# A change to a kernel

A Trainium2 kernel in Tile. Each change is traced through the code before it is run; then its result is given, and at the end why.

## The inputs

From the reference program:

~~~python
D_MODEL = 1024
BATCH = 1
SEQ = 1024
DEPTH = 2
GRID_W = 64
CTX_LEN = 256
N_EVEN = (DEPTH + 1) // 2
N_ODD = DEPTH // 2
LRU_W = D_MODEL // 2
LRU_HEADS = 8
LRU_HD = LRU_W // LRU_HEADS
LRU_C = 8.0
CONV_W = 4
CONV_LEFT = 2
FFT_W = D_MODEL - LRU_W
FFT_GROUPS = 8
FFT_GD = FFT_W // FFT_GROUPS
AB_IN = 2 * LRU_W + FFT_W
NA_HEADS = 16
NA_HD = D_MODEL // NA_HEADS
NA_KH = 8
NA_KW = 16
FFN_HIDDEN = -(-8 * D_MODEL // (3 * 256)) * 256
EPS = 1e-6
kernel_name = 'hybrid_rglru_fnet_natten_dit_block'
_drawn_inputs = setup_inputs
def setup_inputs(seed: int = 0) -> dict:
    key = jax.random.key(seed)
    ks = jax.random.split(key, 25)
    D, F = D_MODEL, FFN_HIDDEN
    u = jax.random.uniform(ks[20], (N_EVEN, 2, LRU_W), jnp.float32, minval=0.9, maxval=0.999)
    a0 = u ** (1.0 / LRU_C)
    return {
        'x': _normal(ks[0], (BATCH, SEQ, D), 1.0),
        'c': _normal(ks[1], (BATCH, D), 1.0),
        'ctx': _normal(ks[2], (BATCH, CTX_LEN, D), 1.0),
        'c_ctx': _normal(ks[3], (D,), 1.0),
        'w_mod': _normal(ks[4], (DEPTH, D, 6 * D), 0.5 * D ** -0.5),
        'b_mod': _normal(ks[5], (DEPTH, 6 * D), 0.02),
        'g_pre_mix': 1.0 + _normal(ks[6], (DEPTH, D), 0.02),
        'g_post_mix': 1.0 + _normal(ks[7], (DEPTH, D), 0.02),
        'g_pre_ffn': 1.0 + _normal(ks[8], (DEPTH, D), 0.02),
        'g_post_ffn': 1.0 + _normal(ks[9], (DEPTH, D), 0.02),
        'w_ffn_gate': _normal(ks[10], (DEPTH, D, F), D ** -0.5),
        'w_ffn_up': _normal(ks[11], (DEPTH, D, F), D ** -0.5),
        'w_ffn_down': _normal(ks[12], (DEPTH, F, D), F ** -0.5),
        'w_in_ab': _normal(ks[13], (N_EVEN, D, AB_IN), D ** -0.5),
        'conv_w': _normal(ks[14], (N_EVEN, CONV_W, LRU_W), CONV_W ** -0.5),
        'conv_b': _normal(ks[15], (N_EVEN, LRU_W), 0.02),
        'lru_w_a': _normal(ks[16], (N_EVEN, 2, LRU_HEADS, LRU_HD, LRU_HD), LRU_HD ** -0.5),
        'lru_b_a': _normal(ks[17], (N_EVEN, 2, LRU_W), 0.02),
        'lru_w_i': _normal(ks[18], (N_EVEN, 2, LRU_HEADS, LRU_HD, LRU_HD), LRU_HD ** -0.5),
        'lru_b_i': _normal(ks[19], (N_EVEN, 2, LRU_W), 0.02),
        'lru_lam': jnp.log(a0) - jnp.log1p(-a0),
        'w_out_ab': _normal(ks[21], (N_EVEN, LRU_W + FFT_W, D), (LRU_W + FFT_W) ** -0.5),
        'w_qkv_na': _normal(ks[22], (N_ODD, D, 3 * D), D ** -0.5),
        'rpb_na': _normal(ks[23], (N_ODD, NA_HEADS, 2 * NA_KH - 1, 2 * NA_KW - 1), 0.1),
        'w_out_na': _normal(ks[24], (N_ODD, D, D), D ** -0.5),
    }
def setup_inputs(seed=0):
    import zlib
    import numpy as np
    out = dict(_drawn_inputs(seed))
    spreads = {}
    factors = {'g_pre_mix': 6.827,
     'g_post_mix': 6.564,
     'g_pre_ffn': 5.192,
     'g_post_ffn': 7.08,
     'lru_b_a': 8.0,
     'lru_b_i': 8.0,
     'rpb_na': 8.0}
    for name, (base, spread) in spreads.items():
        noise = np.random.default_rng([zlib.crc32(name.encode()), seed]).standard_normal(out[name].shape)
        drawn = base * np.exp(spread * noise) if base else spread * noise
        out[name] = __import__('jax').numpy.asarray(drawn.astype(out[name].dtype))
    for name, factor in factors.items():
        out[name] = (out[name] * factor).astype(out[name].dtype)
    return out
~~~

## The kernel

This version passes the check below. Parts that the changes do not touch are left out, as marked.

~~~python
from contextlib import ExitStack
import numpy as np
import concourse.bass as bass
import concourse.tile as tile
from concourse import mybir
F32 = mybir.dt.float32
F32R = mybir.dt.float32r
BF16 = mybir.dt.bfloat16
AF = mybir.ActivationFunctionType
ALU = mybir.AluOpType
PSUM = bass.MemoryType.PSUM
DRAM = bass.MemoryType.DRAM
P = 128
D = 1024
T = 1024
L = 256
TT = T + L
KD = D // P
NF = 22
HEADS = 16
EPS = 1e-6
NEG = -1e30
SEQ = 'C1o N1o S0 D4 R0e R0o T2e H2e L2e T2o H2o L2o E0e E0o C0e N0e V3 A3'
PREP = 1
# ... lines 25 to 31 stand in the diff
DUS = (1, 2, 2, 1)
DU = 1
# ... lines 34 to 39 stand in the diff
MD = (2, 2)
NS = 10
NX = 4
DWD = 6
DX = (4, 1, 1)
KD1 = 2
KM = 0
DM = 0
PB = 1
# ... lines 49 to 51 left out
TS = 26
SBUF0, SBUF1 = 1, 2
BLOCKS = ((0, 1, 2, 3), (4, 5, 6, 7))
CTX = (-2, -1)
class Ahead:
    def __init__(self, loads, depth, ready=None):
        self.loads, self.depth, self.ready, self.got, self.at, self.done = list(loads), depth, ready, [], 0, 0
    def take(self):
        self.at += 1
        return self[self.at - 1]
    def __getitem__(self, i):
        if self.ready is None:
            self.load(i + self.depth + 1)
        else:
            self.load(i + 1)
            self.finish(i + self.ready + 1)
            self.load(i + self.depth + 1)
        return self.got[i]
    def load(self, n):
        while len(self.got) < min(n, len(self.loads)):
            self.got.append(self.loads[len(self.got)]())
    def run(self, n):
        for i in range(self.at, self.at + n):
            self[i]
        self.finish()
    def finish(self, n=None):
        n = len(self.got) if n is None else min(n, len(self.got))
        while self.done < n:
# ... lines 80 to 90 stand in the diff
        ps = kern.t(kern.pp, [P, 512], F32, "g")
        for q, x in enumerate(xs):
            kern.nc.tensor.transpose(ps[:, q * P:(q + 1) * P], x[:, k * P:(k + 1) * P], kern.ident)
        return ps
    def vectors(self, k):
        return self.kern.G[self.l][self.i][:, 0, k:k + 1], self.kern.mt[self.l][:, 3 * self.i, 0, k:k + 1]
    def modulated(self, ps, k, *dsts):
        scale, bias = self.vectors(k)
        for dst in dsts:
            self.kern.nc.scalar.activation(dst, ps, AF.Identity, bias=bias, scale=scale)
    def first(self, rows):
        for k in range(4):
            self.first_of(rows, k)
    def first_of(self, rows, k):
        kern = self.kern
        nc = kern.nc
        xs = [rows[m] for m in range(4)]
        r = kern.row()
# ... lines 109 to 111 left out
        scale, bias = self.vectors(k)
        u = self.unit("B11", k)
        nc.scalar.activation(c11, ps, AF.Copy, scale=scale)
        self.modulated(ps, k, u[:, 0])
        nc.vector.scalar_tensor_tensor(u[:, 1], c11, bias, u[:, 0].bitcast(F32), op0=ALU.add, op1=ALU.subtract)
        self.modulated(self.turned(xs, k + 4), k + 4, b21)
        u = self.unit("B21", k)
        kern.split(b21, u[:, 0], u[:, 1], "dve")
    def second(self, rows):
        kern = self.kern
        xs = [rows[m] for m in range(4, 8)]
        dve, pool = kern.nc.vector.tensor_tensor, kern.nc.gpsimd.tensor_tensor
        sub = ALU.subtract
        for k in range(4):
            r = self.row()
            b12, b22 = r[:, :512], r[:, 512:]
            u = self.unit("B22", k)
            self.modulated(self.turned(xs, k + 4), k + 4, b22, u[:, 0])
            dve(u[:, 1], b22, u[:, 0].bitcast(F32), op=sub)
            ps = self.turned(xs, k)
            self.modulated(ps, k, b12)
            c11, b21 = self.kept[k]
            r1, r2, r3, r4 = (kern.t(kern.yp, [P, 512], F32, "y", bufs=kern.ny) for _ in range(4))
            kern.nc.vector.scalar_tensor_tensor(r1, ps, self.vectors(k)[0], c11, op0=ALU.mult, op1=sub)
            pool(r3, b22, b12, op=sub)
            dve(r2, b22, r1, op=sub)
            pool(r4, b21, r2, op=sub)
            for n, r, e in (("T1", r1, dve), ("T2", r2, dve), ("T3", r3, pool), ("T4", r4, dve)):
                u = self.unit(n, k)
                kern.nc.scalar.activation(u[:, 0], r, AF.Copy)
                e(u[:, 1], r, u[:, 0].bitcast(F32), op=sub)
class Weights:
    def __init__(self, kern, l, cx):
        self.kern, self.l, self.at, self.extra = kern, l, 0 if cx else 512, None
    def tile(self, tag, n, dt=F32R):
        return self.kern.t(self.kern.uw, [P, 2, n], dt, tag)
    def load(self, f):
        kern = self.kern
        self.f = f
        pool = self.extra if f % 2 and self.extra else kern.uw
        self.raw = [kern.t(pool if n in EX else kern.uw, [P, 1024], F32, n) for n in ("rg", "ru")]
        for i in range(2):
            kern.nc.sync.dma_start(out=self.raw[i], in_=kern.a["w_gu"][self.l, f, i])
    def sums(self):
        rg, ru = self.raw
# ... lines 157 to 164 left out
        u = self.tile("ga", 1024)
        self.kern.split(self.raw[0], u[:, 0], u[:, 1])
        self.ga = u
# ... lines 168 to 172 left out
    def up(self):
        u, b = self.tile("up", 1024), self.at
# ... lines 175 to 177 left out
class Pairs(Weights):
    def load(self, j):
        kern = self.kern
        self.raw = [kern.t(kern.uw, [P, 1024], F32, n) for n in ("rg", "ru")]
        for i in range(2):
            kern.nc.sync.dma_start(out=self.raw[i], in_=kern.a["w_qk"][8 * i + j])
class PostNorm:
    def __init__(self, kern, ms, gains, src, store, fast=False):
        self.kern, self.ms, self.gains, self.src, self.put, self.fast = kern, ms, gains, src, store, fast
        self.ys, self.sss, self.xs = {}, {}, {}
    def load(self, tiles):
        for i in tiles:
            m = self.ms[i]
            x = self.xs[i] = self.kern.xrow(m)
            self.kern.nc.sync.dma_start(out=x, in_=self.src(m))
    def done(self, i, half, c, y=None):
        kern = self.kern
# ... lines 195 to 206 left out
        st = kern.t(kern.small, [P, 1], F32, "ss", bufs=8)
        nc.gpsimd.tensor_tensor(st, ss[:, 0:1], ss[:, 1:2], op=ALU.add)
        r = kern.rstd_of(st)
        x1, x2 = (x[:, 512 * h:512 * h + 512] for h in (1 - half, half))
# ... lines 211 to 213 left out
        add.tensor_tensor(x2, x2, y, op=ALU.add)
        self.put(m, x)
class Keep:
    def __init__(self, done):
        self.done = done
    def load(self, tiles):
        pass
class Kernel:
    def __init__(self, ctx, tc, a, out, dbg=None, stage=99):
        self.ctx, self.tc, self.nc, self.a, self.out = ctx, tc, tc.nc, a, out
        self.dbg = dbg or {}
        self.stage = stage
        self.uid = 0
        self.spl = []
    def pool(self, name, bufs=1, space=None, side=None, stack=None):
        kw = dict(name=name, bufs=bufs)
        if space is not None:
            kw["space"] = space
        if side is not None:
            kw["side"] = side
        if space is not DRAM:
            kw["reuse_waits"] = "tile"
        return (stack or self.ctx).enter_context(self.tc.tile_pool(**kw))
    def t(self, pool, shape, dt=F32, tag=None, bufs=None):
        self.uid += 1
        kw = {"name": f"{tag}_{self.uid}", "tag": tag}
        if bufs is not None:
            kw["bufs"] = bufs
        return pool.tile(list(shape), dt, **kw)
    def open_w(self):
        st = self.w_stack = ExitStack()
        self.wraw = self.pool("wraw", bufs=2, side="right", stack=st)
        self.wsp = self.pool("wsp", bufs=2, side="right", stack=st)
    def unit(self):
        return self.t(self.units, [P, 2, 512], F32R, "u")
    def raw(self):
        return self.t(self.raws, [P, 512], F32, "r")
    def row(self):
        return self.unit().bitcast(F32).rearrange("p q n -> p (q n)")
# ... lines 253 to 255 left out
    def split(self, src, hi, lo, eng="act"):
        nc = self.nc
        i = nc.scalar.activation(hi, src, AF.Copy) if eng == "act" else nc.vector.tensor_copy(hi, src)
        j = nc.vector.tensor_tensor(lo, src, hi.bitcast(F32), op=ALU.subtract)
        self.spl.append((i, j))
    def before(self, first, then):
        info = mybir.DependencyInfo(mybir.DependencyClass.NoSync, mybir.DependencyReason.DATA)
        self.tc.add_manual_dep(then.ins, first.ins.name, info, reason="issue order")
# ... lines 264 to 269 left out
    def wload(self, src, unit=None):
        raw = self.raw()
        self.nc.sync.dma_start(out=raw, in_=src)
        return lambda: self.halves(raw, unit)
    def halves(self, raw, unit=None):
# ... lines 275 to 292 left out
        self.mraw = self.pool("mraw", bufs=n, side="left", stack=self.mraw_stack)
    def setup(self):
        nc, a = self.nc, self.a
        self.t(self.pool("even", side="right"), [P, 8], F32, "even")
        cp = self.const = self.pool("const", side="left")
# ... lines 298 to 323 left out
        self.x2 = {m: self.t(self.dram, [P, D], F32, f"x2_{m}") for m in range(-2, 8)}
# ... lines 325 to 333 left out
        st = {}
# ... lines 335 to 347 left out
        st = {"acc": {}}
# ... lines 349 to 374 left out
    def mod_finish(self, l, g, ps, pp, tag):
        nc, a = self.nc, self.a
        bias = self.t(self.mraw, [P, 512], F32, "mraw")
        nc.sync.dma_start(out=bias, in_=a["bmod"][l, g])
        mr = self.t(self.modp, [P, 512], F32, f"mg{max(g, 1)}")
        nc.vector.tensor_tensor(mr, ps, bias, op=ALU.add)
# ... lines 381 to 383 left out
        src = tp.rearrange("p s (v kk r) -> p v kk s r", v=2, kk=2)
# ... lines 385 to 424 left out
    def mixer(self):
# ... lines 426 to 445 left out
        def unit(k, s):
            _, n, ms, w = segs[s]
            ps = self.t(tp, [P, 512], F32, "t")
            for i, m in enumerate(ms):
                nc.tensor.transpose(ps[:, i * P:(i + 1) * P], xt[m][:, k * P:(k + 1) * P], self.ident)
            u = hT[k, s]
            self.modulate_split(ps, 0, 0, k, ((0, n, w),), (hfp, "hf"), u[:, 0], u[:, 1])
        def quarter(q):
            st = {}
            def step(r):
# ... lines 456 to 459 left out
                for j in range(4):
                    k = 4 * r + j
                    raw = self.t(mrp, [P, 512], F32, "mraw")
                    src = a["w_mod"][0, k * P:(k + 1) * P, 0:2048].rearrange("p (v c) -> p v c", v=2)
# ... lines 464 to 466 left out
            def finish():
# ... lines 468 to 472 left out
                src = pt.rearrange("p (v i) (w r) -> p v i w r", v=2, w=2)
# ... lines 474 to 495 left out
        early = {i: [self.t(z0p, [P, 512], F32, "z", bufs=4) for _ in range(2)] for i in first}
# ... lines 497 to 623 left out
        def lru_unit(ct, d):
# ... lines 625 to 629 left out
            rg = self.t(lp, [P, TT], F32, "gt0")
# ... lines 631 to 680 left out
        mods = [f for g in (1, 2) for f in self.mod_steps(0, g, tp, "t")]
# ... lines 682 to 805 left out
    def tok_block(self, ntile, nk, act, post, mid=None, fillers=(), start=0, every=1, order=None, apart=0, then=None):
        us = Ahead([lambda k=k, half=half: act(k, half) for half in range(2) for k in range(nk)], self.du)
        def mm(ps, i, j, w):
            u = us[j][i // 4]
            c = slice(i % 4 * P, i % 4 * P + P)
            k = j % nk
            self.mm3(ps, (u[:, 0, c], u[:, 1, c]), (w[:, 0], w[:, 1]), k == 0, k == nk - 1)
        for half in range(2):
# ... lines 814 to 841 left out
    def out_proj0(self, store, mid_last, cxp, then):
# ... lines 843 to 845 left out
        def wload(bi, half, k):
            c = slice(512 * half, 512 * half + 512)
            if k < 4:
                return self.wload(a["w_out0"][k * P:(k + 1) * P, c])
            j = k - 4
            if bi and half:
                if j < 3:
                    last[j] = self.t(self.uw, [P, (1, 1, 2)[j], 2, 512], F32, ("rg", "ru", "ga")[j])
                r = last[min(j, 2)][:, j // 3]
            else:
                r = self.unit().bitcast(F32)
            ra, rb = r[:, 0], r[:, 1]
            nc.sync.dma_start(out=ra, in_=a["w_outf"][0, j * P:(j + 1) * P, c])
            nc.sync.dma_start(out=rb, in_=a["w_outf"][1, j * P:(j + 1) * P, c])
            nc.vector.scalar_tensor_tensor(ra, rb, self.fsgw[:, j:j + 1], ra, op0=ALU.mult, op1=ALU.add)
            return lambda: self.halves(ra, bi and half and (lambda: self.t(self.uw, [P, 2, 512], F32R, f"s{k - 3}")))
        self.ws = Ahead([lambda b=b, half=half, k=k: wload(b, half, k) for b in range(2) for half in range(2) for k in range(8)], DW, DS[0])
        for bi, ms in enumerate((BLOCKS[0], BLOCKS[1] + CTX)):
            units = {}
            def act(k, half):
                if k in units:
                    return units[k]
                y = self.y0[k]
                u = self.unit()
                src = y[:, L:TT].rearrange("p (r c) -> p c r", c=64)[:, 8 * ms[0]:8 * ms[0] + 32, :]
                dst = [u[:, q].rearrange("p (c r) -> p c r", r=16) for q in range(2)]
                self.split(src, dst[0], dst[1])
                units[k] = [u]
                if bi:
                    c = self.t(cxp, [P, 2, L], F32R, f"cx{k}")
                    self.split(y[:, :L], c[:, 0], c[:, 1])
                    units[k].append(c)
                return units[k]
            def src(m):
                return a["ctx"][(m + 2) * P:(m + 3) * P, :] if m < 0 else a["xcm"][m * P:(m + 1) * P, :]
            def mid():
                self.ws.finish()
                self.ystack.close()
                self.open_u()
                xc = self.t(self.uw, [P, 2, 1024], F32R, "up").bitcast(F32)
                self.xrow = lambda m: self.row() if m >= 0 else xc[:, m + 2]
                mid_last()
            post = PostNorm(self, ms, gg, src, store, FAST)
            self.tok_block(len(ms), 8, act, post, bi and mid or None, order=bi and (4, 5, 0, 1, 2, 3), apart=8, then=bi and then)
    def open_u(self):
        self.u_stack = ExitStack()
        self.uw = self.pool("uw", side="left", stack=self.u_stack)
        for n in "rg up s2 s3 s1 s4 ga ru".split():
            k = {"rg": 1024, "ru": 1024, "up": 2048, "ga": 2048}.get(n, 1024)
            self.t(self.uw, [P, k], F32, n)
    def open_main(self):
        st = self.main_stack = ExitStack()
        self.pp = self.pool("ps_main", bufs=4, space=PSUM, stack=st)
        self.u2 = ExitStack()
        self.units = self.pool("units", bufs=NU, side="right", stack=self.u2)
    def open_y(self, nx=0, side="left", ny=4):
        self.ny = ny
        st = self.y_stack = ExitStack()
        self.yp = self.pool("y", side=side, stack=st)
        if nx:
            xp = self.pool("x", bufs=nx, side=side, stack=st)
            self.xrow = lambda m: self.t(xp, [P, D], F32, "x")
        else:
            self.xrow = lambda m: self.row()
    def load_scale(self, ms, src):
        xs = {}
        for m in ms:
            x = xs[m] = self.row()
            self.nc.sync.dma_start(out=x, in_=src(m))
            self.norm_scale(x, x)
        return xs
    def turn_steps(self, tb, rows, src, cx, cp):
        nc = self.nc
        def load(ms):
            rows.update(self.load_scale(ms, src))
        def turn(k):
            ps = self.t(self.pp, [P, 512], F32, "g")
            for z, m in enumerate(CTX):
                nc.tensor.transpose(ps[:, z * P:(z + 1) * P], rows[m][:, k * P:(k + 1) * P], self.ident)
            u = self.t(cp, [P, 2, L], F32R, f"cx{k}")
            self.modulate_split(ps, 1, 0, k, ((0, L, 1),), None, u[:, 0], u[:, 1])
            cx.append(u)
        return ([lambda: load(BLOCKS[0])] + [lambda k=k: tb.first_of(rows, k) for k in range(4)]
                + [lambda: load(CTX)] + [lambda k=k: turn(k) for k in range(KD)])
    def ffn_up(self, l, W, T, hd, cx=None, fillers=()):
        nc, pp = self.nc, self.pp
        st = ExitStack()
        tp = self.pool("ut", side="left", stack=st)
        if not cx:
            W.extra = self.pool("ux", side="left", stack=st)
        add, sub = ALU.add, ALU.subtract
# ... lines 937 to 945 left out
        def plain(w1, w2):
            ps = self.t(pp, [P, 512], F32, "d")
            for k in range(KD):
                u, at = W.u[w2 if k // 4 else w1]
                c = slice(at + k % 4 * P, at + k % 4 * P + P)
                self.mm3(ps[:, :L], (u[:, 0, c], u[:, 1, c]), (cx[k][:, 0], cx[k][:, 1]), k == 0, k == KD - 1)
            return ps[:, :L]
        late = lambda: None
        for f in range(NF):
            def keep(n, h, f=f):
                if cx:
# ... lines 957 to 960 left out
            more = f + 1 < NF
            if more:
                W.load(f + 1)
            p1 = self.t(tp, [P, 512], F32, "p1", bufs=PB if cx else 2)
            ha = self.t(tp, [P, 512], F32, "ha", bufs=PB if cx else 2)
            hb = self.t(tp, [P, 512], F32, "hb", bufs=1 if cx else 2)
            ua, ub = (self.t(tp, [P, 512], F32, n) for n in ("ua", "ub"))
            ps = prod("A11", "B11", "d")
            nc.scalar.activation(p1, ps, AF.Copy)
            ps = prod("A12", "B21", "d")
            dve(ha, ps, p1, op=add)
            late()
            nc.scalar.activation(ha, ha, AF.Silu)
            if cx:
                pg = plain("A11", "A12")
                hc = self.t(tp, [P, L], F32, "hc", bufs=2)
                nc.scalar.activation(hc, pg, AF.Silu)
# ... lines 978 to 982 left out
            p5 = prod("S1", "T1", "d")
            dve(ub, p5, ub, op=add)
# ... lines 985 to 988 left out
            dve(ua, ps, p1, op=add)
# ... lines 990 to 992 left out
            dve(hb, p5, ua, op=add)
            pool(hb, hb, ub, op=ALU.mult)
            if cx or f % 2:
# ... lines 996 to 1000 left out
            if not cx:
                if f % 2:
                    ha0, s3 = even
                    dve(s3, hb, s3, op=sub)
                    keep("S2", s3)
                    dve(ha0, s3, ha0, op=add)
# ... lines 1007 to 1009 left out
                def late(f=f, ha=ha, hb=hb, ub=ub, keep=keep):
                    if f % 2:
                        dve(ub, ha, s3, op=sub)
# ... lines 1013 to 1016 left out
            if cx:
                pu = plain("A21", "A22")
                dve(hc, pu, hc, op=ALU.mult)
                nc.sync.dma_start(out=hd[NF // 2 + f // 4][:, f % 4 * L:f % 4 * L + L], in_=hc)
            if more:
                W.up()
            if fillers:
                fillers.pop(0)()
        late()
        st.close()
    def ffn_down(self, l, blocks, hd, src, store, gg, fillers=((), ()), start=(0, 0), every=(1, 1), between=None):
        def load(b, i):
            h = self.unit().bitcast(F32)
            self.nc.sync.dma_start(out=h, in_=hd[i][:, :, 512 * b:512 * b + 512])
            return h
        def loadc(i):
            h = self.row()
            n = min(4, NF - 4 * i) * L
            self.nc.sync.dma_start(out=h[:, :n], in_=hd[NF // 2 + i][:, :n])
            return h
        h = Ahead([lambda b=b, i=i: load(b, i) for b in range(2) for i in range(NF // 2)], DH)
        hc = Ahead([lambda i=i: loadc(i) for i in range((NF + 3) // 4)], 1)
        for b, ms in enumerate(blocks):
            if b and between:
                between()
            def act(k, half, b=b, ms=ms):
                u = [self.unit()]
                with self.tc.issue_after(self.last[0].ins) if b + half + k == 0 else ExitStack():
                    self.split(h[NF // 2 * b + k // 2][:, k % 2], u[0][:, 0], u[0][:, 1])
                if len(ms) > 4:
                    u.append(self.unit())
# ... lines 1048 to 1054 stand in the diff
        wp = self.pool("wd", side="right", stack=st)
        up = self.pool("sp", bufs=NS, side="left", stack=st)
        cp = self.pool("c", side="left", stack=st)
        xp = self.pool("x", bufs=NX, side="left", stack=st)
        add, sub = ALU.add, ALU.subtract
        pool, dve = nc.gpsimd.tensor_tensor, nc.vector.tensor_tensor
        self.xrow = lambda m: self.t(xp, [P, D], F32, "x")
        unit, self.unit = self.unit, lambda: self.t(up, [P, 2, 512], F32R, "u")
        K = NF // 2
        w = {}
        def wload(r, c, k):
            u = w[r, c, k] = self.t(wp, [P, 512], F32, f"w{r}{c}{k}")
            o = (2 * k + r) * P
            nc.sync.dma_start(out=u, in_=self.a["w_down"][l, o:o + P, 512 * c:512 * c + 512])
# ... lines 1069 to 1072 left out
        def ahead(n):
            p, k = divmod(n, K)
            need = (n + 1, K + 2 * k + 2, 3 * K + k + 1)[p] if p < 3 else 4 * K
            while loads and 4 * K - len(loads) < need + DWD:
                wload(*loads.pop(0))
# ... lines 1078 to 1082 left out
        def wsplit(n):
            p, k = divmod(n, K)
            _, r, c = prods[p]
            return self.halves(w[r, c, k])
        xs = Ahead([lambda n=n: xload(n) for n in range(7 * K)], DX[0], DX[1])
        ws = Ahead([lambda n=n: wsplit(n) for n in range(7 * K)], DX[2])
        with self.tc.high_priority(HP):
            ahead(0)
            xs.load(DX[0])
            if HS:
                self.spl = []
                xs.finish(HS)
                ws.load(HS)
# ... lines 1096 to 1098 left out
        p1, c11, p5, u4 = ([self.t(cp, [P, 512], F32, f"{n}{i}") for i in range(4)] for n in ("p1", "c11", "p5", "u4"))
        gg = []
        posts = [PostNorm(self, ms, gg, src, store, True) for ms in BLOCKS]
        def combine(p, i, ps):
            if p == 0:
                nc.scalar.activation(p1[i], ps, AF.Copy)
            elif p == 1:
                dve(c11[i], ps, p1[i], op=add)
                posts[0].done(i, 0, c11[i], c11[i])
            elif p == 2:
                nc.scalar.activation(p5[i], ps, AF.Copy)
            elif p == 3:
                dve(p1[i], ps, p1[i], op=add)
                dve(u4[i], p1[i], p5[i], op=add)
# ... lines 1113 to 1115 left out
            elif p == 5:
                dve(p1[i], ps, p1[i], op=add)
                dve(p5[i], p1[i], p5[i], op=add)
                posts[1].done(i, 1, p5[i], p5[i])
            else:
                dve(p1[i], ps, p1[i], op=add)
                posts[1].done(i, 0, p1[i])
        def mm(ps, i, u, v, k):
            c = slice(i * P, i * P + P)
            self.mm3(ps, (u[:, 0, c], u[:, 1, c]), (v[:, 0], v[:, 1]), k == 0, k == K - 1)
        for p in range(7):
            ps = [self.t(pp, [P, 512], F32, "dg"[p % 2]) for _ in range(4)]
            n0 = p * K
            apart = KD1 if p == 6 else KM
            if p in (4, 6):
                posts[p // 6].load(range(4))
            kept = []
            for k in range(K):
                ahead(n0 + k)
                if n0 + k == 2:
                    gg.append(self.gain_rows(l, 2, 0, cp, pp, "g"))
                u, v = xs.take(), ws.take()
# ... lines 1138 to 1140 left out
                if k < K - apart:
                    for i in range(4):
                        mm(ps[i], i, u, v, k)
                else:
                    kept.append((u, v))
            for i in range(4):
                for z, (u, v) in enumerate(kept):
                    mm(ps[i], i, u, v, K - apart + z)
                combine(p, i, ps[i])
        st.close()
        self.unit = unit
    def value_loads(self, unit, s1):
# ... lines 1153 to 1155 left out
        def src(r, c, k):
            return w[(4 * r + k) * P:(4 * r + k + 1) * P, 2048 + 512 * c:2560 + 512 * c]
        def raw(r, c, k):
            u = self.raw()
            self.nc.sync.dma_start(out=u, in_=src(r, c, k))
            return u
        def later(u):
            return lambda: self.halves(u, unit)
        def sum1(k):
            a, b = raw(0, 1, k), raw(1, 1, k)
            pool(s1(k), a, b, op=add)
            return later(s1(k))
        def sum2(k):
            a = raw(0, 0, k)
            pool(s1(k), s1(k), a, op=sub)
            return later(s1(k))
        def sum4(k):
            a = raw(1, 0, k)
            pool(a, a, s1(k), op=sub)
            return later(a)
        def sum3(k):
# ... lines 1177 to 1190 stand in the diff
            v = c.rearrange("p (z c) -> p z c", c=64)
            nc.scalar.activation(hi, v, AF.Copy)
            nc.vector.tensor_tensor(lo, v, hi.bitcast(F32), op=ALU.subtract)
            nc.sync.dma_start(out=self.vd[:, m + 2, half].rearrange("p z c -> p (z c)"),
                              in_=u.bitcast(F32).rearrange("p z c -> p (z c)"))
        def mm(ps, u, w, start, stop):
            for i, p in enumerate(ps):
                c = slice(i * P, i * P + P)
                self.mm3(p, (u[:, 0, c], u[:, 1, c]), (w[:, 0], w[:, 1]), start, stop)
# ... lines 1200 to 1205 stand in the diff
                w = self.ws.take()
                mm(d, tb.u[("B11", "B21")[r], k], w, k == 0, k == 3)
                mm(g, cx[4 * r + k], w, r == 0 and k == 0, r == 1 and k == 3)
# ... lines 1209 to 1226 stand in the diff
                mm(ps, tb.u[name, k], self.ws.take(), k == 0, k == 3)
            return enumerate(ps)
        pool = nc.gpsimd.tensor_tensor
        for i, ps in product("g", "T1"):
            nc.scalar.activation(p5[i], ps, AF.Copy)
        u4 = [self.t(vp, [P, 512], F32, "y", bufs=self.ny) for _ in range(4)]
        for i, ps in product("d", "T2"):
            dve(p1[i], ps, p1[i], op=add)
            pool(u4[i], p1[i], p5[i], op=add)
        for i, ps in product("g", "B22"):
            dve(u4[i], ps, u4[i], op=add)
            put(4 + i, 0, u4[i])
        for i, ps in product("d", "T3"):
            dve(p1[i], ps, p1[i], op=add)
            pool(p5[i], p1[i], p5[i], op=add)
            put(4 + i, 1, p5[i])
        for i, ps in product("g", "T4"):
            dve(p1[i], ps, p1[i], op=add)
            put(i, 1, p1[i])
    def queries_and_keys(self, W, T, cx):
        nc, pp = self.nc, self.pp
        st = ExitStack()
        tp = self.pool("qt", side="left", stack=st)
        add = ALU.add
        pool, dve = nc.gpsimd.tensor_tensor, nc.vector.tensor_tensor
        def put(c, scale, dst):
            n = c.shape[-1]
            u = self.t(tp, [P, 2, 512], F32R, "qo", bufs=2)
            nc.scalar.activation(u[:, 0, :n], c, AF.Copy, scale=scale)
            nc.vector.scalar_tensor_tensor(u[:, 1, :n], c, scale, u[:, 0, :n].bitcast(F32), op0=ALU.mult, op1=ALU.subtract)
            nc.sync.dma_start(out=dst, in_=u[:, :, :n].bitcast(F32))
# ... lines 1258 to 1265 left out
        for j in range(8):
            q, kt = self.qd[j], self.kd[j]
            more = j < 7
            if more:
                W.load(j + 1)
            p1, ha, hb, ua, ub = (self.t(tp, [P, 512], F32, n) for n in ("p1", "ha", "hb", "ua", "ub"))
            ps = prod("A11", "B11", "d")
            nc.scalar.activation(p1, ps, AF.Copy)
            ps = prod("A12", "B21", "d")
            dve(ha, ps, p1, op=add)
            put(ha, 0.125, q[:, :, 0:512])
# ... lines 1277 to 1281 left out
            p5 = prod("S1", "T1", "d")
            dve(ub, p5, ub, op=add)
# ... lines 1284 to 1287 left out
            dve(ua, ps, p1, op=add)
            pool(ub, ub, ua, op=add)
            put(ub, 0.125, q[:, :, 512:])
            dve(ua, p7, ua, op=add)
            dve(hb, p5, ua, op=add)
            put(hb, 1.0, kt[:, :, L + 512:])
            ps = prod("A22", "T4", "g")
            dve(ua, ps, ua, op=add)
            put(ua, 1.0, kt[:, :, L:L + 512])
            ps = self.t(pp, [P, 512], F32, "d")
            for k in range(KD):
                u, at = W.u["A22" if k // 4 else "A21"]
                c = slice(at + k % 4 * P, at + k % 4 * P + P)
                self.mm3(ps[:, :L], (u[:, 0, c], u[:, 1, c]), (cx[k][:, 0], cx[k][:, 1]), k == 0, k == KD - 1)
            put(ps[:, :L], 1.0, kt[:, :, 0:L])
            if more:
                W.up()
        st.close()
    def attention(self):
        nc, a = self.nc, self.a
        st = ExitStack()
        def pin(i):
            self.tc.keep_in_program_order(i)
            return i
        self.kst = ExitStack()
        op_ = self.pool("oT", side="left", stack=self.kst)
        self.oT = [self.t(op_, [P, T], F32, f"oT{j}") for j in range(8)]
        sps = self.pool("ps_s", bufs=1, space=PSUM, stack=st)
# ... lines 1316 to 1322 stand in the diff
        for b in bint:
            nc.gpsimd.memset(b[:, 0:256], 0.0)
            nc.gpsimd.memset(b[:, 640:896], 0.0)
        nc.gpsimd.memset(bedge[0][:, 256:512], 0.0)
        nc.gpsimd.memset(bedge[1][:, 0:256], 0.0)
        sc = self.t(sps, [P, 1536], F32, "s")
        pts = []
        for i in range(2):
# ... lines 1331 to 1336 left out
        def prep(h):
# ... lines 1338 to 1340 left out
            kt = self.t(kd, [P, TT], F32, "kd")
            qt = self.t(qd, [P, 2, T], F32, "qd")
            for e in range(2):
                nc.sync.dma_start(out=kt[64 * e:64 * e + 64, :], in_=self.kd[j][own, e, :])
                nc.sync.dma_start(out=qt[64 * e:64 * e + 64, :, :], in_=self.qd[j][own, :, :])
# ... lines 1346 to 1355 left out
        def scores(n):
            h, i = divmod(n, 8)
            kt, qt, _ = heads[h]
            def local(i, at):
                ta, tb = max(i - 1, 0), min(i + 1, 7)
                nl = (tb - ta + 1) * P
                at = at - nl if at == 512 else at
                for q in range(2):
                    pin(nc.tensor.matmul(sc[:, at:at + nl], qt[:, q, i * P:(i + 1) * P], kt[:, L + ta * P:L + ta * P + nl],
                                     start=(q == 0), stop=(q == 1)))
            local(i, 512)
            for e in range(2):
                for q in range(2):
                    pin(nc.tensor.matmul(sc[:, 512 + L * e:512 + L * e + L], qt[:, q, (i + e) * P:(i + e + 1) * P], kt[:, 0:L],
                                     start=(q == 0), stop=(q == 1)))
            local(i + 1, 1024)
        live, pt_of, pos = {}, {}, {}
        def max_of(n):
# ... lines 1374 to 1378 left out
            w = nl + L
            ps = sc[:, 512 - nl:512 + L] if i % 2 == 0 else sc[:, 768:1024 + nl]
            bias = bedge[0] if i == 0 else bedge[1] if i == 7 else bi[:, 256:896] if i % 2 == 0 else bi[:, 0:640]
# ... lines 1382 to 1387 left out
        def exp_of(n):
            s, mx, sm, _ = live[n]
# ... lines 1390 to 1393 left out
        def normal_of(n):
            s, _, sm, nl = live[n]
            pin(nc.gpsimd.tensor_tensor(s, s, sm.to_broadcast([P, nl + L]), op=ALU.mult))
        def turn(n):
            h, i = divmod(n, 8)
            pb, half = divmod(i, 2)
            pt = pt_of[n // 2] = pts[n // 2 % 2]
            s, _, _, nl = live.pop(n)
            tp = self.t(tps, [P, 5, P], F32, "pt")
            cx = [nl, nl + P] if half == 0 else [0, P]
            loc = [q * P + (L if half else 0) for q in range(nl // P)]
            if half == 0 and nl == 384:
                order, i0 = loc[0:1] + cx + loc[1:], 0
            else:
                order, i0 = cx + loc, 1
# ... lines 1409 to 1428 left out
        def rows(p):
# ... lines 1430 to 1441 left out
        def add(p):
            own, _ = rows(p)
# ... lines 1444 to 1463 left out
    def out_proj1(self, src, store, mid_last, then):
        gg = [self.gain_rows(1, 1, 0, self.yp, self.pp, "g")]
        self.ws = Ahead(self.wrows(self.a["w_out1"], 0, 8) * 2, DW, DS[2])
        for bi, ms in enumerate(BLOCKS):
            units = {}
            def act(k, half, ms=ms, units=units):
                if k not in units:
                    u = self.unit()
                    units[k] = [u]
                    self.split(self.oT[k][:, ms[0] * P:ms[0] * P + 512], u[:, 0], u[:, 1])
                return units[k]
            self.tok_block(len(ms), 8, act, PostNorm(self, ms, gg, src, store, FAST),
                           mid_last if bi else None, order=bi and range(4), apart=8, then=bi and then)
    def run(self):
# ... lines 1478 to 1480 left out
        self.raws = self.pool("raws", bufs=NR, side="right")
        self.open_main()
        cst = ExitStack()
        cp = self.pool("cx", side="right", stack=cst)
        self.open_y(side="right", ny=6)
        x1, x2, x3 = (lambda m: self.x1[m]), (lambda m: self.x2[m]), (lambda m: self.x3[m])
        cx, rows = [], {}
        def normed(m, apart=False):
            x = rows[m]
            if apart:
                rows[m] = self.row()
            self.norm_scale(x, rows[m])
        def first0():
            self.ws.run(8)
            for m in range(4):
                normed(m)
            tb.first(rows)
        def then0():
            W.load(0)
            W.sums()
            W.gate()
        def ctx0():
            for m in CTX:
                self.norm_scale(rows[m], rows[m])
            for k in range(KD):
                ps = self.t(self.pp, [P, 512], F32, "g")
                for z, m in enumerate(CTX):
                    nc.tensor.transpose(ps[:, z * P:(z + 1) * P], rows[m][:, k * P:(k + 1) * P], self.ident)
                u = self.t(cp, [P, 2, L], F32R, f"cx{k}")
                self.modulate_split(ps, 0, 1, k, ((0, L, 1),), (self.yp, "y"), u[:, 0], u[:, 1])
                cx.append(u)
        def store1(m, x):
            nc.sync.dma_start(out=self.x1[m], in_=x)
            rows[m] = x
        tb = Blocks(self, 0)
        W = Weights(self, 0, True)
        self.du = DUS[0]
        self.out_proj0(store1, first0, cp, {0: then0, 1: ctx0, 2: lambda: normed(4), 3: lambda: normed(5), 4: lambda: normed(6)})
        normed(7, True)
        W.splits()
        W.up()
        tb.second(rows)
        self.y_stack.close()
        hd = [self.t(self.dram, [P, 2, T], F32, f"hd{i}") for i in range(NF // 2)]
        hd += [self.t(self.dram, [P, 4 * L], F32, f"hc{i}") for i in range((NF + 3) // 4)]
        self.open_mraw(2)
        mods = [f for g in range(3) for f in self.mod_steps_dve(1, g, self.pp, "g", (0, 1) if g == 0 else (0,))]
        self.ffn_up(0, W, tb, hd, cx, mods[:9])
# ... lines 1529 to 1534 stand in the diff
        cst = ExitStack()
        cp = self.pool("cxq", side="right", stack=cst)
        vst = ExitStack()
        vp = {}
        rows.clear()
        cx = []
        self.vd = self.t(self.dram, [P, 10, 2, 4, 256], F32, "vd")
        self.qd = [self.t(self.dram, [P, 2, T], F32, f"qd{j}") for j in range(8)]
        self.kd = [self.t(self.dram, [P, 2, TT], F32, f"kd{j}") for j in range(8)]
        def store2(m, x):
            nc.sync.dma_start(out=self.x2[m], in_=x)
            if m >= 4:
                rows[m] = self.row()
                self.norm_scale(x, rows[m])
        def between():
            self.mraw_stack.close()
            vp["u"] = self.pool("vu", bufs=4, side="right", stack=vst)
        def vrow():
            return self.t(vp["v"], [P, 1024], F32, "s1", bufs=2)
        s1 = {}
        def s1_of(k):
# ... lines 1556 to 1562 stand in the diff
        self.ffn_down(0, (BLOCKS[0] + CTX, BLOCKS[1]), hd, x1, store2, gg,
                      (mods[9:], self.turn_steps(tb, rows, x2, cx, cp)), (0, TS), (2, 1), between)
        self.y_stack.close()
# ... lines 1566 to 1576 stand in the diff
        W.gate()
        W.splits()
        W.up()
        self.queries_and_keys(W, tb, cx)
# ... lines 1581 to 1586 stand in the diff
        self.open_y(6, side="right")
        tb = Blocks(self, 1)
        W = Weights(self, 1, False)
        rows.clear()
        def mid2():
            self.ws.run(8)
            for m in range(4):
                normed(m)
            tb.first(rows)
            self.kst.close()
            self.open_u()
        def then2():
            W.load(0)
            W.sums()
            W.gate()
        def store3(m, x):
            getattr(nc, STQ).dma_start(out=self.x3[m], in_=x)
            rows[m] = x
        self.du = DUS[2]
        self.out_proj1(x2, store3, mid2, {0: lambda: (then2(), normed(4)), 1: lambda: normed(5), 2: lambda: normed(6)})
        normed(7, True)
        W.splits()
        W.up()
        tb.second(rows)
        self.y_stack.close()
        hd = {(n, i): self.t(self.dram, [P, 2, 512], F32, f"h{n}{i}") for n in ("A11", "A12", "A22", "S1", "S2", "S3", "S4")
              for i in range((NF + 3) // 4)}
        self.ffn_up(1, W, tb, hd, None)
        self.u_stack.close()
        self.u2.close()
# ... lines 1617 to 1619 left out
        self.main_stack.close()
def dft_tables():
    def cs(n, rows, cols, scale):
        m = (np.arange(rows)[:, None] * np.arange(cols)[None, :]) % n
        ang = 2.0 * np.pi * m / n
        return (np.cos(ang) * scale).astype(np.float32), (np.sin(ang) * scale).astype(np.float32)
    cx, sx = cs(1024, 512, 512, 1.0 / 256.0)
# ... lines 1627 to 1632 left out
    return cx, sx, cc, sc, xd
def fourier_order():
    return [(g, j, True) for g in range(8) for j in range(33)] + [(g, j, False) for g in range(8) for j in range(1, 32)]
def prep(x, c, ctx, c_ctx, w_mod, b_mod, g_pre_mix, g_post_mix, g_pre_ffn, g_post_ffn, w_ffn_gate, w_ffn_up, w_ffn_down,
# ... lines 1637 to 1642 left out
    o["cc"] = np.stack([np.asarray(c)[0], np.asarray(c_ctx)]).reshape(2, KD, P).transpose(2, 1, 0)
# ... lines 1644 to 1667 left out
    cp = np.concatenate([np.asarray(conv_w)[0], np.asarray(conv_b)], 0)
# ... lines 1669 to 1682 left out
    order = fourier_order()
# ... lines 1684 to 1737 left out
~~~

## The check

Each version is built for the chip and then run in the instruction-level simulator with its race detector on. The run must end, and the outputs must be finite and agree with the reference within bounds. A version can fail by a data race, a semaphore race, a deadlock, NaN or inf, wrong values, a read of memory that it has not written, or a refusal by the build. The simulator fills memory that was never written with NaN and refuses most reads of bytes that still belong to an earlier tile. Tile gives a tile its slot at its first write; tiles of one tag take their slots in the order in which the code first writes them, while other ready work may be reordered; a deadlock over slots is found when the kernel is built.

## Change 1, to the kernel above

~~~diff
--- before.py
+++ after.py
@@ -25,7 +25,7 @@
 HIPRI = 600
 SBUFS = 6
 ORDER = 'qd kd bias s ot vd pt'
-ASIDE = 'left'
+ASIDE = ("qd", "kd", "bias")
 NU = 28
 DW = 4
 DS = (1, 2, 1, 1)
@@ -34,6 +34,7 @@
 DH = 2
 NR = 4
 KL = 8
+KL0 = 3
 EX = ("ru",)
 HP = 600
 HS = 1
@@ -80,11 +81,11 @@
             self.got[self.done] = self.got[self.done]()
             self.done += 1
 class Blocks:
-    def __init__(self, kern, l, i=1, row=None):
+    def __init__(self, kern, l, i=1, row=None, early=None):
         self.kern, self.l, self.i, self.u, self.kept = kern, l, i, {}, []
-        self.row = row or kern.row
+        self.row, self.early = row or kern.row, early or kern.unit
     def unit(self, name, k):
-        u = self.u[name, k] = self.kern.unit()
+        u = self.u[name, k] = self.early() if name in ("B11", "B21") else self.kern.unit()
         return u
     def turned(self, xs, k):
         kern = self.kern
@@ -1048,7 +1049,7 @@
                     self.split(hc[k // 4][:, k % 4 * L:k % 4 * L + L], u[1][:, 0, :L], u[1][:, 1, :L])
                 return u
             self.tok_block(len(ms), NF, act, PostNorm(self, ms, gg, src, store, b == 1 and l == 1), None, fillers[b], start[b], every[b],
-                           order=b and l and range(4), apart=KL)
+                           order=b and range(4), apart=KL if l else KL0)
     def ffn_down1(self, l, hd, src, store):
         nc, pp = self.nc, self.pp
         st = ExitStack()
@@ -1177,14 +1178,14 @@
             a, b = raw(0, 0, k), raw(0, 1, k)
             pool(a, a, b, op=sub)
             return later(a)
-        plain = [lambda r=r, c=c, k=k: self.wload(src(r, c, k), unit) for c in range(2) for r in range(2) for k in range(4)]
+        plain = [lambda r=r, c=c, k=k: self.wload(src(r, c, k), unit) for c in (1, 0) for r in range(2) for k in range(4)]
         sums = [lambda f=f, k=k: f(k) for f in (sum1, sum2, sum4, sum3) for k in range(4)]
         return plain + sums + [lambda k=k: self.wload(src(1, 1, k), unit) for k in range(4)]
     def values_of(self, vp, tb, rows, cx):
         nc, pp = self.nc, self.pp
         dve = nc.vector.tensor_tensor
         add = ALU.add
-        p1, p5 = ([self.t(vp, [P, 512], F32, f"{n}{i}") for i in range(4)] for n in ("p", "q"))
+        p5, p1 = ([self.t(vp, [P, 512], F32, f"{n}{i}") for i in range(4)] for n in ("q", "p"))
         def put(m, half, c):
             u = self.t(vp, [P, 2, 512], F32R, "vo", bufs=2).rearrange("p q (z c) -> p (q z) c", c=P)
             hi, lo = u[:, :, :64], u[:, :, 64:]
@@ -1200,6 +1201,12 @@
         def banks(tag, n=4):
             return [self.t(pp, [P, 512], F32, tag) for _ in range(n)]
         g = banks("g", 2)
+        for k in range(KD):
+            mm(g, cx[k], self.ws.take(), k == 0, k == KD - 1)
+        for i, m in enumerate(CTX):
+            put(m, 1, g[i])
+        tb.second(rows)
+        g = banks("g", 2)
         for r in range(2):
             d = banks("d")
             for k in range(4):
@@ -1209,18 +1216,12 @@
             if r == 0:
                 for i in range(4):
                     nc.scalar.activation(p1[i], d[i], AF.Copy)
-                tb.second(rows)
         for i in range(4):
             c = self.t(vp, [P, 512], F32, "y", bufs=self.ny)
             dve(c, d[i], p1[i], op=add)
             put(i, 0, c)
         for i, m in enumerate(CTX):
             put(m, 0, g[i])
-        g = banks("g", 2)
-        for k in range(KD):
-            mm(g, cx[k], self.ws.take(), k == 0, k == KD - 1)
-        for i, m in enumerate(CTX):
-            put(m, 1, g[i])
         def product(tag, name):
             ps = banks(tag)
             for k in range(4):
@@ -1316,7 +1317,7 @@
         tps = self.pool("ps_pt", bufs=2, space=PSUM, stack=st)
         ops = self.pool("ps_o", bufs=1, space=PSUM, stack=st)
         size = {"qd": 2, "kd": 2, "ot": 2, "vd": 2, "s": SBUFS}
-        pools = {n: self.pool(n, bufs=size.get(n, 1), side=ASIDE, stack=st) for n in ORDER.split()}
+        pools = {n: self.pool(n, bufs=size.get(n, 1), side="right" if n in ASIDE else "left", stack=st) for n in ORDER.split()}
         ptp, vd, bp, sp, ot, kd, qd = (pools[n] for n in ("pt", "vd", "bias", "s", "ot", "kd", "qd"))
         bint = [self.t(bp, [P, 896], F32, f"bi{i}") for i in range(2)]
         bedge = [self.t(bp, [P, 512], F32, f"be{e}") for e in range(2)]
@@ -1529,6 +1530,11 @@
         self.mraw_stack.close()
         self.u_stack.close()
         cst.close()
+        self.u2.close()
+        fst = ExitStack()
+        early = self.pool("early", bufs=8, side="right", stack=fst)
+        self.u2 = ExitStack()
+        self.units = self.pool("units", bufs=NU - 8, side="right", stack=self.u2)
         self.open_y(6, ny=6)
         self.open_mraw()
         gg = [self.gain_rows(0, 2, w, self.yp, self.pp, "g") for w in range(2)]
@@ -1556,7 +1562,7 @@
             if k // 2 not in s1:
                 s1[k // 2] = vrow()
             return s1[k // 2][:, 512 * (k % 2):512 * (k % 2) + 512]
-        tb = Blocks(self, 1, 0, vrow)
+        tb = Blocks(self, 1, 0, vrow, lambda: self.t(early, [P, 2, 512], F32R, "u"))
         down = self.wrows(self.a["w_down"][0], 0, NF)
         self.ws = Ahead(down * 2 + self.value_loads(lambda: self.t(vp["u"], [P, 2, 512], F32R, "u"), s1_of), DW, DS[1])
         self.du = DUS[1]
@@ -1566,11 +1572,14 @@
         self.u_stack = ExitStack()
         vp["v"] = self.yp = self.pool("v", side="left", stack=self.u_stack)
         vrow()
+        self.t(vp["v"], [P, 512], F32, "y", bufs=self.ny)
         self.values_of(vp["v"], tb, rows, cx)
         self.u_stack.close()
         vst.close()
         self.u_stack = ExitStack()
         self.uw = self.pool("uq", side="left", stack=self.u_stack)
+        for n in "rg ru ga s4 s1 s3 s2 up".split():
+            self.t(self.uw, [P, 2048 if n in ("ga", "up") else 1024], F32, n)
         W = Pairs(self, 1, True)
         W.load(0)
         W.sums()
@@ -1581,6 +1590,7 @@
         self.u_stack.close()
         cst.close()
         self.u2.close()
+        fst.close()
         self.main_stack.close()
         self.attention()
         self.open_main()
~~~

### Trace

1. Hunks in order.
- `ASIDE`: a tuple; attention pools qd, kd, bias move to the right side.
- `KL0 = 3`: new constant.
- `Blocks`: B11/B21 units come from `early`, default `kern.unit`.
- `ffn_down`: `order=b and range(4)` and `apart=KL0` for layer 0.
- `value_loads`: plain weights load as c=1, then c=0.
- `values_of`: tags q and p are created in swapped order. The context c=1 product (PSUM "g") moves to the front, and `tb.second(rows)` moves before the r loop.
- `attention`: side chosen per pool.
- `run`: `units` is closed and reopened with 20 slots beside `early` (8 slots). Placeholder tiles are added in pools v and uq, and `fst.close()` is added.

2. Does the weight order match the takes? `plain` now yields (c=1,r=0,k=0..3), (c=1,r=1,k=0..3), then c=0. The new loop `mm(g, cx[k], self.ws.take(), k == 0, k == KD - 1)` takes eight. Take k=5 is r=1,k=1, rows (4+1)*128, paired with cx[5]. Take 7 pairs row block 7 with cx[7]. `put(m, 1, g[i])` stores half 1, which is c=1. The r loop then takes c=0 with `cx[4 * r + k]` and B11/B21, stored as half 0. The total stays 16 plain + 16 sums + 4. All of cx is written by `turn(k)`, fillers of block 1 of `ffn_down`, before `values_of`. Values agree.

3. PSUM tag g, 4 slots of one bank. The first g pair takes 2 and is freed by the two puts. `second` takes two g tiles per k through `turned`, each freed by ScalarE/VectorE reads. The second g pair follows. Before the change that pair stayed live across `second`; now it does not, so pressure falls. Each group opens with `start` in its own tile: `k == 0`, or `r == 0 and k == 0`.

4. Pool `early`, 8 slots. `first_of` calls `unit("B11", k)` and `unit("B21", k)` for k=0..3, exactly 8 tiles, with no slot reuse. They are read in the r loop and in `queries_and_keys`, and `fst.close()` comes after both.

5. Pool stack on the right: raws, cx, old units are affected. `open_main` opens units, then cx opens above it. Now `cst.close()` is followed by `self.u2.close()`, last in first out; the y pool closed earlier. Then early, units, cxq, vu open. They close as `vst`, `cst`, `u2`, `fst`, which is the reverse. Size: 8+20 slots of 4 KiB = 112 KiB, equal to 28 × 4 KiB. Are old units still needed? `W` is finished, `hd` is in DRAM, `rows.clear()` drops the rows, and `tb` is rebuilt. The layer-1 `Blocks(self, 1)` binds `kern.unit`, which looks up `self.units` at call time, reopened by `open_main`.

6. Units in block 0 of `ffn_down`, 20 slots. `act` takes 2 units per step with `du = 2`, so about 6 are live. `h` with `DH = 2` holds about 3, and `hc` holds 2. Weight halves through `wrows` (left out) add a few at depth `DS[1] = 2`. x rows come from pool x, since `open_y(6, ny=6)` sets nx=6. With `apart=3` up to three steps are held: 6 units plus 3 weights, while the next half's prefetch adds roughly 4+2. The sum is near 20 at the half boundary: held acts 6, ahead acts 4, weights 3+2, h about 3, hc 2 = 20. At the end of half 0 the h prefetch has run on into block 1's entries 11 and 12, and `hc` is exhausted.

7. A point from step 6: in half 1, `act(k, 1)` indexes `h[k // 2]` again from 0. `Ahead` keeps `got`, so those are the same tiles. All 11 h tiles and 6 hc tiles would then stay live through both halves: 17 units plus 2 prefetched. With 28 slots that leaves 9 for acts and weights; with 20 it leaves 1, while one step needs two act units and a weight. This needs testing against the passing code. The printed `act` has no cache, and `us` in `tok_block` is `act(k, half) for half in range(2) for k in range(nk)`. So `h[0]` is read at (k=0, half 0) and again at (k=0, half 1). Between those reads h[0..10] and hc[0..5] are all written.

8. Is that count consistent with `NU = 28`? At k=21 of half 0, `h[10]` loads up to 10+2+1 = 13 tiles and hc holds 6, giving 19. Slots go at first write, so only the current step's two act units and one weight unit must be live together; prefetched ones may wait in tag order. 19+3 = 22, plus look-ahead written between: acts two steps ahead (4) and weights, which gives about 28. That agrees with the passing constant and confirms that the tiles persist. The passing `apart=KL` = 8 for layer 0 would, if applied in both halves of block 0, hold 8×3 = 24 more, which exceeds 28. The lines using `apart` in `tok_block` are left out. Since `order` was `b and l and range(4)`, falsy for l=0, the passing build shows that `apart` cannot have been acting on block 0. The holding in step 6 therefore does not apply there.

9. Block 0 after the change: `order` is `0`, so the behaviour is as before, but with 20 slots. Is the pool really the 20-slot one? `load` uses `self.unit()`, `loadc` uses `self.row()`, which is `self.unit()`, which reads `self.units`, reopened with `bufs=NU - 8` before `ffn_down`. B11/B21 are written only in block 1's fillers, so in block 0 the eight `early` slots relieve nothing.

10. Following it with numbers, ignoring weights. At act k=16 of half 0, `h[8]` has loaded h[0..10] and `hc[4]` has loaded hc[0..5]: 17 tiles. At k=18, `h[9]` adds h[11]: 18. At k=20, `h[10]` adds h[12]: 19. h[11] and h[12] are read only in block 1, and h[0] is released only after half 1 rereads it. Act 20 needs `u[0]` and `u[1]` together for the matmuls over six tiles. With `du = 2`, act 19 and act 20 are written before step 18's matmuls in code order, but the matmuls of steps 18 and 19 free their units independently. At step 21 the persistent 19 plus `u[0]` and `u[1]` make 21. `u[0]` alone feeds tiles 0..3 and could be released before `u[1]` is written, provided its weight sits elsewhere or is already placed. The weight goes through `halves(raw, unit)`, whose default pool is left out; `value_loads` passes its own `vu` pool, which points to the default being `self.unit()`. A matmul needs weight and act together: 19+2 = 21 > 20. Tiles of tag "u" are first written in code order, so h[12] takes its slot before `u[0]` of act 20 is written.

11. Remaining places. The placeholder tiles are never written and take no slot. Attention's side move changes placement after units are closed, and its total cannot be formed. In `second`, y tiles use `bufs=kern.ny` = 6, the same value as the new placeholder.

12. Weighing. Values, PSUM groups and pool order close. Block 0 of the layer-0 down projection pins 19 of 20 units until half 1, and the next step needs at least an act and a weight. The unseen piece is the weight's pool; if weights lived elsewhere, one free slot might cycle. The forecast is a slot deadlock found at build.

Verdict before the run: it deadlocks (chance of passing: 14 in 100).

### Result

The version deadlocked.

~~~text
DeadlockException: Deadlock detected!
Tile x_1900_10721 (needed by I-10722, InstDMACopy from kernel.py::193) is waiting for a slot of tag 'x' of pool 'x' (bufs=6); all of that tag's slots are held by x_1671_9431, x_1672_9433, x_1673_9435, x_1674_9437, x_1675_9439, x_1676_9441.
Tile u_1635_9269 (needed by I-9272, InstActivation from kernel.py::259) is waiting for a slot of tag 'u' of pool 'units' (bufs=20); all of that tag's slots are held by u_1494_8568, u_1495_8570, u_1496_8572, u_1498_8577, u_1499_8579, u_1503_8590, u_1524_8674, u_1526_8679, u_1538_8748, u_1553_8823, u_1555_8828, u_1567_8897, u_1581_8971, u_1583_8976, u_1595_9045, u_1609_9119, u_1611_9124, u_1623_9193, u_1633_9264, u_1636_9270.
Tile r_1656_9381 (needed by I-9382, InstDMACopy from kernel.py::273) is waiting for a slot of tag 'r' of pool 'raws' (bufs=4); all of that tag's slots are held by r_1630_9238, r_1634_9267, r_1644_9311, r_1648_9340.
Tile mraw_1717_9632 (needed by I-9633, InstDMACopy from kernel.py::331) is waiting for a slot of tag 'mraw' of pool 'mraw' (bufs=3); all of that tag's slots are held by mraw_1713_9622, mraw_1715_9626, mraw_1716_9629.
Tile acc_1714_9624 (needed by I-9625, InstTensorScalarPtr from kernel.py::359) is waiting for a slot of tag 'acc' of pool 'mraw' (bufs=2); all of that tag's slots are held by acc_1639_9297, acc_1689_9482.
If the tiles on a line above must be live at the same time, raise bufs= for their tag or give some of them another tag.
  line 1743, in kernel: with _tile.TileContext(nc) as tc, ExitStack() as ctx:
~~~

## Trying a fix

Steps 7 and 10 found it: act tile u_1635 (I-9272) waits on tag u, bufs=20, nineteen slots likely pinned by h and hc, set off by NU - 8. The other lines likely follow. Reloading h and hc per half ends the pinning and keeps the early pool.

~~~diff
--- before.py
+++ after.py
@@ -1036,6 +1036,6 @@
             self.nc.sync.dma_start(out=h[:, :n], in_=hd[NF // 2 + i][:, :n])
             return h
-        h = Ahead([lambda b=b, i=i: load(b, i) for b in range(2) for i in range(NF // 2)], DH)
-        hc = Ahead([lambda i=i: loadc(i) for i in range((NF + 3) // 4)], 1)
+        h = Ahead([lambda b=b, i=i: load(b, i) for b in range(2) for half in range(2) for i in range(NF // 2)], DH)
+        hc = Ahead([lambda i=i: loadc(i) for half in range(2) for i in range((NF + 3) // 4)], 1)
         for b, ms in enumerate(blocks):
             if b and between:
@@ -1044,8 +1044,8 @@
                 u = [self.unit()]
                 with self.tc.issue_after(self.last[0].ins) if b + half + k == 0 else ExitStack():
-                    self.split(h[NF // 2 * b + k // 2][:, k % 2], u[0][:, 0], u[0][:, 1])
+                    self.split(h[NF // 2 * (2 * b + half) + k // 2][:, k % 2], u[0][:, 0], u[0][:, 1])
                 if len(ms) > 4:
                     u.append(self.unit())
-                    self.split(hc[k // 4][:, k % 4 * L:k % 4 * L + L], u[1][:, 0, :L], u[1][:, 1, :L])
+                    self.split(hc[(NF + 3) // 4 * half + k // 4][:, k % 4 * L:k % 4 * L + L], u[1][:, 0, :L], u[1][:, 1, :L])
                 return u
             self.tok_block(len(ms), NF, act, PostNorm(self, ms, gg, src, store, b == 1 and l == 1), None, fillers[b], start[b], every[b],
~~~

Each h and hc tile is now dead a few steps after its load, so block 0 holds about seven of them and leaves some thirteen slots for acts and weights. Indices rise through halves and blocks, and the values stay the same. Block 1 loses its pinned tiles too, which makes room for rows and kept tiles. The main risk is second, which needs exactly 20 slots at its peak. Chance of passing: 70 in 100.

The patched version passed the check.

The pass confirms that the tiles kept for the second half starved `units`, and the patch cures that without touching the `early` pool or `bufs=NU - 8`; it was not run on a chip. It gives up the reuse of loaded tiles: h and hc are read from DRAM once per half. By the depths of the two `Ahead` lists, in code order block 0 holds about five of these tiles at a time, three h and two hc, not seven. The forecast's slot counts rest partly on left-out lines, and the pass does not prove them. No other printed place needs mending.

## Why change 1 failed

The deciding rule comes from the check and the message: tiles of one tag that must be live together cannot exceed `bufs`. `Ahead` keeps every tile in `got`, and a tile that half 1 reads again cannot give up its slot before that read. Before the change 28 slots left nine beside the pinned ones, enough for the acts and weights of block 0.

On a chip. The build stops while the instructions are being ordered, so no program exists and nothing reaches a chip.

The trace in hindsight. Steps 7, 9 and 10 decided it: the reread pins 11 h and 6 hc tiles, h[11] and h[12] are prefetched and held for block 1, `early` relieves nothing in block 0, and h[12] takes its slot before `u[0]` of act 20.

Step 6 was false: "`h` with `DH = 2` holds about 3, and `hc` holds 2". Before the patch the counts reach 13 and 6, as steps 7 and 8 corrected. The patched version brings them down to a few live tiles by reloading per half.

Step 8's reading of `apart` and step 10's pool for the weight rested on left-out lines. The message likely settles the second: the one holder beside the nineteen, created just before a raw tile, is likely a weight half in `units`. How `apart` acts on block 0 stays open.

To carry over. When a change lowers `bufs` of a shared tag, count at the fullest step the tiles that are kept, as through `Ahead.got`, for a later reread, plus prefetches and the operands one matmul needs together. Check also that slots split off into another pool are used in that same phase.
